# A change to a kernel

A Trainium2 kernel in raw Bass. Each change is traced through the code before it is run; then its result is given, and at the end why.

## The inputs

From the reference program:

~~~python
D_MODEL = 1024
BATCH = 1
SEQ = 128
DEPTH = 2
DEC_BATCH = 1
DEC_SEQ = 512
PAST_LEN = 128
GRID_W = 64
HEAD_DIM = 64
A_HEADS = 8
A_KV_HEADS = 2
WINDOW = 128
ATTN_BLOCK = 128
B_HEADS = 4
CONV_W = 5
GDN_CHUNK = 64
C_HEADS = 4
HGRN_CHUNK = 64
D_A = A_HEADS * HEAD_DIM
D_KV = A_KV_HEADS * HEAD_DIM
D_B = B_HEADS * HEAD_DIM
D_C = C_HEADS * HEAD_DIM
D_MIX = D_A + D_B + D_C
D_IN = (D_A + 2 * D_KV) + (4 * D_B + 4 * B_HEADS) + 5 * D_C
D_FF = 2816
N_EXPERTS = 8
TOP_K = 2
EXPERT_FF = 1024
ROPE_THETA = 10000.0
NORM_EPS = 1e-5
MASK_VALUE = -1e30
TINY = 1e-30
F32 = jnp.float32
kernel_name = 'hybrid_flow_backbone_step'
~~~

The reference program's inputs, by name, type and shape:

~~~text
x_prompt: float32 [1, 128, 1024]
x_sample: float32 [1, 512, 1024]
cache_k: float32 [1, 2, 128, 2, 64]
cache_v: float32 [1, 2, 128, 2, 64]
state_gdn: float32 [1, 2, 2, 4, 64, 64]
state_hgrn: float32 [1, 2, 2, 4, 64, 64]
c: float32 [1, 1024]
c_ctx: float32 [1024]
w_mod: float32 [2, 1024, 6144]
b_mod: float32 [2, 6144]
w_in: float32 [2, 1024, 3088]
conv_w: float32 [2, 5, 768]
attn_sink: float32 [2, 8]
gdn_a_log: float32 [2, 2, 4]
gdn_dt_bias: float32 [2, 2, 4]
gdn_norm_w: float32 [2, 64]
hgrn_lb: float32 [2, 2, 256]
hgrn_norm_w: float32 [2, 64]
w_out: float32 [2, 1024, 1024]
ln_g: float32 [2, 2, 1024]
ln_b: float32 [2, 2, 1024]
ffn_w1: float32 [1, 1024, 2816]
ffn_w3: float32 [1, 1024, 2816]
ffn_w2: float32 [1, 2816, 1024]
moe_router: float32 [1, 1024, 8]
moe_router_b: float32 [1, 8]
moe_w1: float32 [1, 8, 1024, 1024]
moe_w3: float32 [1, 8, 1024, 1024]
moe_w2: float32 [1, 8, 1024, 1024]
~~~

## The kernel

This version passes the check below. Parts that the changes do not touch are left out, as marked.

~~~python
from contextlib import ExitStack
import numpy as np
import concourse.bass as bass
from concourse import mybir
ALU = mybir.AluOpType
ACT = mybir.ActivationFunctionType
F32 = mybir.dt.float32
F16 = mybir.dt.float16
BF16 = mybir.dt.bfloat16
AX_X = mybir.AxisListType.X
P = 128
D = 1024
KT = D // P
LAT = 512
CTX = 128
NT = LAT + CTX
TT = NT // P
DEPTH = 2
# ... lines 19 to 21 left out
NE = 8
# ... lines 23 to 37 left out
ATT_SCALE = HD ** -0.5
# ... lines 39 to 41 left out
_WIDTH = [("ident", P), ("skip", 2), ("blk", P), ("rot", P), ("rev", 2 * P), ("am", 5 * P), ("tie", 64), ("mean", 1), ("tile", 17),
          ("gap", 4), ("hg", 2 * 8 * P), ("room", 2 * 8 * P), ("cos", LAT), ("sin", LAT), ("sel", 32),
          ("zero", D), ("near", 2 * 6 * 32), ("wide", 4 * 2 * 64), ("first", 3 * 64)]
# ... lines 45 to 51 left out
def constant_table():
# ... lines 53 to 88 left out
    put("wide", pairs[:, 1:5] * np.array([-1.0, 1.0, 1.0, 1.0]).reshape(1, 4, 1, 1))
# ... lines 90 to 94 left out
    before = np.where(b >= a, 0.0, -1e30)
    after = np.where(b <= a, 0.0, -1e30)
# ... lines 97 to 195 left out
def weight_plan():
    names, loops = [], {}
    for l in range(DEPTH):
        j = ["qa0", "qa1", "kv", "f0", "f1", "b0", "b1", "b2", "gb", "ba", "i", "gc", "qc"]
# ... lines 200 to 228 left out
def release(l, what):
    if what.startswith("wo"):
        return f"{l}.wo{2 * int(what[2]) + 1}"
    return f"{l}." + {"qa0": "q1", "qa1": "q3", "kv": "va", "b0": "b1", "b1": "b3", "b2": "b5",
                      "gb": "gb1", "ba": "ba", "f0": "f0b", "f1": "f1b", "i": "ib", "qc": "qc1", "gc": "gc1"}[what]
def backbone_kernel(nc, x_prompt, x_sample, cache_k, cache_v, state_gdn, state_hgrn, c, c_ctx, w_mod, b_mod, w_in,
# ... lines 235 to 237 left out
    PS, PS_BASE = psum_plan()
    WP, WP_BASE, WNAMES, SPLIT, SPLIT_BASE = weight_plan()
# ... lines 240 to 246 left out
    with ctx:
# ... lines 248 to 259 left out
        xT = sb("xT", [P, KT, NT])
# ... lines 261 to 274 left out
        modT = sb("modT", [P, DEPTH, 48, 2])
# ... lines 276 to 288 left out
        ps = ctx.enter_context(nc.psum_tensor("ps", [P, SLOTS, 1024], F32))
# ... lines 290 to 293 left out
        w13 = [over(f"w13_{i}", [P, 4096], a) for i, a in
               enumerate((ADDR["xT"], ADDR["xT"] + 16384, ADDR["wbuf"]))]
        w2m = [over(f"w2m_{i}", [P, 2048], a) for i, a in enumerate((ADDR["xT"] + 32768, ADDR["wbuf"] + 16384))]
# ... lines 297 to 312 left out
        dg = over("dg", [P, TT, 2, P], ADDR["xT"])
# ... lines 314 to 373 left out
        zmod = [mem(arena, KT * NT + D * i, KT, P) for i in range(2)]
# ... lines 375 to 431 left out
        LA, LNB, ZA, SP, LAP, EGL, GC, SB = (gates[:, i] for i in range(8))
# ... lines 433 to 436 left out
        sg = {n: sem(n) for n in (
            "act_chain dve_chain pool_chain "
            "c_in tab_in hg_in rope_in cache_in state_in out_done yt_out w_hi w_lo wr_hi wr_ready "
# ... lines 440 to 444 left out
            "near_in wide_ready ltc_ready tt_ready t5_act t6_act ah_clear centred sq_ready rstd_ready scaled xn_ready v_in v_exp "
# ... lines 446 to 469 left out
        class Lane:
            def __init__(self, eng, chain):
                self.eng, self.chain, self.made, self.took = eng, chain, {}, {}
            def do(self, ins, to=None):
                s = to or self.chain
                self.made[s] = self.made.get(s, 0) + 1
                ins.then_inc(sg[s], 1)
                self.eng.wait_ge(sg[s], self.made[s])
            def need(self, s, n=1):
                self.took[s] = self.took.get(s, 0) + n
                self.eng.wait_ge(sg[s], self.took[s])
# ... lines 481 to 491 left out
        def wpiece(slot, n=256):
            return wbuf[:, slot, 0:8 * n].rearrange("p (k n) -> p k n", k=KT)
        IN_PIECES = ["qa0", "qa1", "kv", "f0", "f1", "b0", "b1", "b2", "gb", "i", "gc", "qc"]
# ... lines 495 to 505 left out
        def split_parts(what):
            region, n, _ = split_of(what)
            return parts(region[:, 0:KT * n], KT, n)
# ... lines 509 to 528 left out
        PIECES = ((0, slice(0, 128)), (0, slice(128, 320)), (0, slice(320, LAT)), (1, slice(LAT, NT)))
# ... lines 530 to 539 left out
        def _(sp):
# ... lines 541 to 551 left out
            def freed(slot):
# ... lines 553 to 555 left out
                if what == "ffn":
                    sp.wait_ge(sg["w_lo"], SPLIT_BASE[l] + 3 * (SLABS[l] - 1) + slot + 1)
# ... lines 558 to 560 left out
                else:
                    sp.wait_ge(sg["w_lo"], SPLIT[f"{l}.{what}"] + 1)
            def fetch(name):
                slot, turn = WP[name]
# ... lines 565 to 567 left out
                dst = wpiece(slot)
# ... lines 569 to 582 left out
                elif what == "ba":
                    parts = [(wpiece(slot, 16), cols(w_in, OFF_BA, 16))]
# ... lines 585 to 590 left out
            def slab(l, w1, w3, w2, i):
                for slot, src, dst in ((0, w1, wpiece(0)), (1, w3, wpiece(1)),
                                       (2, w2, wbuf[:, 2, :].rearrange("p (t n) -> p t n", t=2))):
                    sp.wait_ge(sg["w_lo"], i * 3 + (SPLIT_BASE[l] + slot - 2))
                    sp.dma_start(dst, src).then_inc(w_full[slot], 64)
            blank = table[:, CONST_AT["zero"][0]:CONST_AT["zero"][0] + D]
            for l in range(DEPTH):
                lo = 0 if l == 0 else WNAMES.index("1.qa0")
                for name in WNAMES[lo:WNAMES.index(f"{l}.wo3") + 1]:
# ... lines 600 to 603 left out
                    if l and WNAMES.index(name) - lo < (MT + 1) // 2:
                        for j in range(MT)[2 * (WNAMES.index(name) - lo):][:2]:
# ... lines 606 to 648 left out
                sp.wait_ge(ps_free[slot], turn + 1)
                sp.dma_start(x1_rows[t * P:(t + 1) * P, :], x1tok[:, t % 4, :]).then_inc(sg["x1_out" if t else "x1_first"], 16)
            sp.wait_ge(sg["tiles_ready"], 1)
            owner, fresh = {}, {}
            for s in range(MS):
                if s + 4 < MS:
                    j = (s + 4) // MQ
                    if j not in owner:
                        owner[j] = sp.value_load(tile_e[0:1, j:j + 1], min_val=0, max_val=NE - 1)
                        fresh[j] = sp.value_load(tile_c[0:1, j:j + 1], min_val=0, max_val=1)
                    for p in range(2):
                        sp.wait_ge(sg["m_lo13"], 2 * s + p + 1)
                        stage(bass.ds(owner[j], 1), s + 4, p, fresh[j])
                if 4 <= s + 1 < MS:
                    sp.wait_ge(sg["m_lo2"], s - 2)
                    stage(bass.ds(owner[(s + 1) // MQ], 1), s + 1, 2, fresh[(s + 1) // MQ])
            sp.wait_ge(sg["m_lo2"], MS - 3)
            for i, src in enumerate((g2_rows[0], g2_rows[1], b_mod[1, 5 * D:6 * D], ln_g[1, 1], ln_b[1, 1])):
                sp.dma_start(rowg[:, i, :], src.partition_broadcast(P)).then_inc(sg["row_in"], 16)
            sp.wait_ge(sg["m_lo2"], MS - 2)
            sp.wait_ge(sg["x1_out"], 16 * (TT - 1))
            for t in range(TT):
                sp.dma_start(xr[:, t, :], x1_rows[t * P:(t + 1) * P, :]).then_inc(sg["xr_in"], 16)
            for t in range(TT):
                sp.wait_ge(sg["lnb_ready"], t + 1)
                dst, r = yo[t]
                sp.dma_start(dst[0, r:r + P, :], yg[:, 0, t, :]).then_inc(sg["yt_out"], 16)
            sp.wait_ge(sg["yt_out"], 16 * TT)
            sp.wait_ge(sg["out_done"], OUTS * DEPTH)
        @block.gpsimd
        def _(pool):
            L = Lane(pool, "pool_chain")
            g = nc.gpsimd
            def lower(l, what):
                L.need("w_hi")
                _, n, _ = split_of(what)
                L.do(g.tensor_tensor(split_parts(what)[1], wpiece(WP[f"{l}.{what}"][0], n), split_parts(what)[0],
                                     ALU.subtract), "w_lo")
            def send(l, S, dst):
                for f in range(2):
# ... lines 689 to 695 stand in the diff
                pool.dma_start(mem(arena, 4096, 2 * LAT), table[:, NRES:NRES + 2 * LAT]).then_inc(sg["rope_in"], 16)
                pool.dma_start(cachek[:, :], cache_k[0, l].rearrange("t g d -> t (g d)")).then_inc(sg["cache_in"], 16)
                pool.dma_start(cachev[:, :], cache_v[0, l].rearrange("t g d -> t (g d)")).then_inc(sg["cache_in"], 16)
                L.do(g.memset(mem(mix, 0, PADN), 0.0), "pad_zero")
                for what in IN_PIECES[2:9] + ["ba"] + IN_PIECES[9:]:
                    lower(l, what)
                if l == 0:
                    L.need("wr_hi")
                    L.do(g.tensor_tensor(wr2[1], wr[:, :, :], wr2[0], ALU.subtract), "wr_ready")
                L.done(f"{l}.kout")
                pool.dma_start(new_k[0, l].rearrange("t g d -> t (g d)"), koutb[:, :]).then_inc(sg["out_done"], 16)
                pool.dma_start(new_v[0, l].rearrange("t g d -> t (g d)"), va[:, 4, :]).then_inc(sg["out_done"], 16)
                L.full(f"{l}.qc1")
                L.do(g.memset(hT[:, 4:8, :], 0.0), "o_zero")
                L.need("conv_silu")
                L.do(g.tensor_tensor(sqb, cv[:, 0:4, :], cv[:, 0:4, :], ALU.mult), "l2_sq")
                for x, (n, t) in enumerate(units):
                    L.done(f"{l}.O{n}_{t}")
                    c = slice(n * P, (n + 1) * P)
                    L.do(g.tensor_copy(oa2[0][:, t, c], oat[x % 4]))
                    L.do(g.tensor_tensor(oa2[1][:, t, c], oat[x % 4], oa2[0][:, t, c], ALU.subtract), "oa_lo")
                L.need("lf_ready")
                L.done(f"{l}.gate")
                L.done(f"{l}.kv4")
                L.need("egl_ready")
                def values(n):
                    if n >= 2:
                        L.full(f"{l}.gs{n - 2}")
                    for d in range(2):
                        cc = chunk(d, n)
                        L.do(g.tensor_tensor(kd[n % 2][:, 256 * d:256 * d + 256].rearrange("p (h j) -> p h j", h=4),
                                             ktok[:, cc].rearrange("p (h j) -> p h j", h=4),
                                             EGL[:, d, 4 * cc:4 * cc + 4].unsqueeze(2).broadcast_to([P, 4, HD]), ALU.mult),
                             "kd_ready" if d else None)
                def decayed_keys(n):
                    L.need("eg_ready")
                    if n >= 3:
                        L.full(f"{l}.r{n - 3}")
                    for d in range(2):
                        cc = cv_col(chunk(d, n))
# ... lines 736 to 772 left out
                def lower_gates(n):
                    L.need("lp_hi")
                    for d in range(2):
                        L.do(g.tensor_tensor(lp[n % 2][1][:, d], lf[:, chunk(d, n), d * 256:(d + 1) * 256],
                                             lp[n % 2][0][:, d], ALU.subtract), "lp_lo" if d else None)
# ... lines 778 to 811 left out
                for what in OUT_PIECES:
                    lower(l, what)
# ... lines 814 to 819 left out
                def slab(i):
                    for j in range(3):
                        pool.wait_ge(sg["w_hi"], i * 3 + (sbase + j + 1))
                        v = parts(SPLIT_FFN[j], KT, 256)
                        g.tensor_tensor(v[1], wpiece(j), v[0], ALU.subtract).then_inc(sg["w_lo"], 1)
                    for t in range(2):
                        pool.wait_ge(sg["a_hi"], i * 2 + (A_BASE[l] + t + 1))
                        g.tensor_tensor(a2[1][:, t], gbuf[:, t], a2[0][:, t], ALU.subtract).then_inc(sg["a_lo"], 1)
                with pool.Fori(0, SLABS[0]) as s:
                    slab(s)
                L.made["w_lo"] = sbase + 3 * SLABS[l]
                L.took["w_hi"] = sbase + 3 * SLABS[l]
# ... lines 832 to 840 left out
            def rows_of(j):
                pool.dma_start(xg[:, j % 2, :], xs_rows[j * P:(j + 1) * P, :]).then_inc(xg_in[j % 2], 16)
            rows_of(1)
            for s in range(MS + 3):
                if s >= 6 and s % MQ == 2:
                    j = (s - 6) // MQ
                    pool.wait_ge(sg["m_yact"], j + 1)
                    pool.wait_ge(sg["m_ydve"], j + 1)
                    pool.dma_start(ys_rows[j * P:(j + 1) * P, :], yb[j % 2][:, :]).then_inc(ys_out[j % 2], 16)
                if s < MS:
                    pool.wait_ge(sg["m_ahi"], s + 1)
                    g.tensor_tensor(a16[:, s % 2, 1, :], aval[:, s % 2, :], a16[:, s % 2, 0, :],
                                    ALU.subtract).then_inc(sg["m_alo"], 1)
                if s % MQ == 0 and 2 <= s // MQ + 2 < MT:
                    j = s // MQ
                    pool.wait_ge(sg["m_xt"], j + 1)
                    rows_of(j + 2)
            pool.wait_ge(ys_out[0], 16 * ((MT + 1) // 2))
            pool.wait_ge(ys_out[1], 16 * (MT // 2))
            for t in range(TT):
                for i in range(2):
                    pool.indirect_dma_start(yg[:, i, t, :], None, ys_rows,
                                            bass.IndirectOffsetOnAxis(ap=slot_i[:, i, t:t + 1], axis=0),
                                            bounds_check=MT * P - 1, oob_is_err=False).then_inc(yg_in[t], 16)
        @block.scalar
        def _(act):
            L = Lane(act, "act_chain")
            a = nc.scalar
            def copy(dst, src, job=None, scale=1.0):
                ins = a.activation(dst, src, ACT.Copy, scale=scale)
                L.free(ins, job) if job else L.do(ins)
            def upper(l, what):
                slot, turn = WP[f"{l}.{what}"]
                _, n, before = split_of(what)
                act.wait_ge(w_full[slot], 64 * (turn + 1))
                L.do(a.activation(wpiece(slot, n), wpiece(slot, n), ACT.Copy, scale=WS))
                if before:
                    L.full(release(l, before))
                L.do(a.activation(split_parts(what)[0], wpiece(slot, n), ACT.Copy), "w_hi")
            def tokens_in(t):
# ... lines 881 to 886 stand in the diff
            par_in = [(rows[0:96, 0, :], b_mod.rearrange("l (t p) -> (l t) p", p=P)),
                      (rows[0:32, 1, :], ln_g.rearrange("l i (k p) -> (l i k) p", p=P)),
                      (rows[32:64, 1, :], ln_b.rearrange("l i (k p) -> (l i k) p", p=P)),
                      (rows[64:124, 1, :], conv_w.rearrange("l w (t p) -> (l w t) p", p=P))]
            par_in += [(rows[2 * i:2 * i + 2, 2, f * HD:(f + 1) * HD], w)
                       for i, w in enumerate((gdn_norm_w, hgrn_norm_w)) for f in range(2)]
            par_in += [(sink[:, :], attn_sink.rearrange("l h -> (l h)").partition_broadcast(P)),
                       (alog[:, :], gdn_a_log.rearrange("l d h -> (l d h)").partition_broadcast(P)),
                       (dtb[:, :], gdn_dt_bias.rearrange("l d h -> (l d h)").partition_broadcast(P)),
                       (lbrow.rearrange("p l n -> p (l n)"), hgrn_lb.rearrange("l d n -> (l d n)").partition_broadcast(P)),
                       (brr[:, :], moe_router_b[0].partition_broadcast(P)),
                       (wr[:, :, :], moe_router[0].rearrange("(k p) e -> p k e", p=P))]
            o, n = CONST_AT["sel"]
            par_in.append((sel, table[:, o:o + n]))
            assert len(par_in) == PAR_DMAS
            for o, i in par_in:
                act.dma_start(o, i).then_inc(sg["tab_in"], 16)
            L.free(a.activation(siluc[:, 0:16].rearrange("p (k g) -> p g k", g=2),
                                L.full("cT")[:, 0:16].rearrange("p (g k) -> p g k", g=2), ACT.Silu), "cT")
            s = L.full("par")
            copy(par[:, 0:96], s[:, 0:96])
            copy(par[:, P:P + 124], s[:, P:P + 124])
            copy(par[:, 2 * P:2 * P + 4], s[:, 2 * P:2 * P + 4], "par")
            upper(0, "qa0")
            tokens_in(0)
            for t in range(TT):
                if t + 1 < TT:
                    tokens_in(t + 1)
                upper_h(t)
            upper(0, "qa1")
            for l in range(DEPTH):
                J = lambda name: f"{l}.{name}"
                if l:
                    act.wait_ge(sg["out_done"], OUTS * l)
                for t in range(4):
                    if t == 2:
                        upper(l, "kv")
                    copy(qk[:, t, :], L.full(J(f"q{t}"))[:, 0:NT], J(f"q{t}"), IWS)
                upper(l, "f0")
                copy(qk[:, 4, :], L.full(J("ka"))[:, 0:NT], J("ka"), IWS)
                copy(va[:, :, :], L.full(J("va"))[:, 0:NT].rearrange("p (t n) -> p t n", t=TT), J("va"), IWS)
                upper(l, "f1")
                if l == 0:
                    L.need("lb_in")
                    L.do(a.activation(wr[:, :, :], wr[:, :, :], ACT.Copy, scale=WS))
# ... lines 932 to 934 left out
                for h in range(2):
                    for part, t0, t1 in (("a", 0, 4), ("b", 4, 5)):
                        j = J(f"f{h}{part}")
                        s = L.full(j)[:, 0:(t1 - t0) * 256].rearrange("p (t n) -> p t n", n=256)
                        L.free(a.activation(lf[:, t0:t1, h * 256:(h + 1) * 256], s, ACT.Exp, scale=-IWS), j)
                    upper(l, ("b0", "b1")[h])
                L.need("pad_zero")
                for t in range(6):
                    s = L.full(J(f"b{t}"))
                    L.do(a.activation(pad[:, t, 2:2 + LAT], s[:, 0:LAT], ACT.Copy, scale=IWS))
                    ins = a.activation(pad[:, t, 4 + LAT:4 + NT], s[:, LAT:NT], ACT.Copy, scale=IWS)
# ... lines 946 to 950 left out
                for t in range(2):
                    L.free(a.activation(gbc[:, t, :], L.full(J(f"gb{t}"))[:, 0:NT], ACT.Silu, scale=IWS), J(f"gb{t}"))
# ... lines 953 to 959 left out
                for t in range(2):
                    L.free(a.activation(gbc[:, 2 + t, :], L.full(J(f"gc{t}"))[:, 0:NT], ACT.Silu, scale=IWS), J(f"gc{t}"))
# ... lines 962 to 965 left out
                def exps(x):
# ... lines 967 to 972 left out
                    for f in range(2):
                        ins = a.activation(S[:, f, 0:w], s[:, f, 0:w], ACT.Exp, bias=sm[:, 2 + f:3 + f],
                                           scale=ATT_SCALE, accum_out=sm[:, 4 + f:5 + f])
# ... lines 976 to 983 left out
                def side(x):
# ... lines 985 to 988 left out
                    if x == 3:
                        L.need("ab_in")
                        for v in (SB, SP):
                            L.do(a.activation(v, v, ACT.Exp, scale=-1.0))
                            L.do(a.activation(v, v, ACT.Ln, bias=1.0), "ab_exp" if v is SP else None)
                    if 5 <= x < 9:
# ... lines 995 to 998 left out
                        L.free(a.activation(rsb[t % 2], L.full(j)[:, 0:CVW], ACT.Ln, bias=eps[:, 1:2]), j)
                        L.do(a.activation(rsb[t % 2], rsb[t % 2], ACT.Exp, scale=-0.5), "l2_r")
# ... lines 1001 to 1030 left out
                act.dma_start(near.rearrange("p d v i -> p (d v i)"),
                              table[:, CONST_AT["near"][0]:CONST_AT["wide"][0]]).then_inc(sg["near_in"], 16)
                act.dma_start(mem(wflat, 4608, 512), table[:, CONST_AT["wide"][0]:CONST_AT["first"][0]]).then_inc(sg["near_in"], 16)
# ... lines 1034 to 1055 left out
                def negate(dst, j, m, sign=-1.0):
                    s = L.full(j)[:, 0:m * dst.shape[2]].rearrange("p (m i) -> p m i", m=m)
                    L.free(a.activation(dst, s, ACT.Copy, scale=sign), j)
# ... lines 1059 to 1150 left out
                def wide(u):
                    n, x = divmod(u, 4)
                    L.done(J(f"A{u}"))
                    s = ps[:, 2 + u % 2].rearrange("p (f i) -> p f i", f=2)[:, :, 192:320]
                    if u == 0:
                        L.need("ah_clear")
                    if n >= 2:
                        L.full(J(f"hs{n - 2}"))
                    for i, (kr, w, qr) in enumerate(wide_blocks(x // 2)):
                        L.do(a.activation(AH[n % 2][kr:kr + w, x:x + 5:4, qr:qr + w], s[kr:kr + w, :, qr:qr + w], ACT.Copy),
                             "wide_ready" if i == 2 else None)
# ... lines 1162 to 1166 left out
                def roots(r, s, j=None):
                    ins = a.activation(r, s, ACT.Ln, scale=1.0 / HD, bias=eps[:, 0:1])
                    L.free(ins, j) if j else L.do(ins)
                    L.do(a.activation(r, r, ACT.Exp, scale=-0.5), "rs_ready")
                keys(0)
                decays(1)
                for u in range(UNITS):
# ... lines 1174 to 1176 left out
                    if x == 0 and n:
                        place(n - 1)
                    if x == 0 and n < 4:
                        keys(n + 1)
                    wide(u)
                    if x == 2 and n < 3:
                        upper_gates(n + 2)
                    if u == 1:
                        roots(ors, L.full(J("rs0"))[:, 0:NT], J("rs0"))
                    if u == 3:
                        L.need("o_ready")
                        roots(ors, L.full(J("rs1"))[:, 0:NT], J("rs1"))
                        L.do(a.activation(og2[0][:, 0], hT[:, 4, :], ACT.Copy), "om_hi")
                    if u == 5:
                        L.need("o_ready")
                        L.do(a.activation(og2[0][:, 1], hT[:, 5, :], ACT.Copy), "om_hi")
                    if u == 18:
                        L.full(J("hs3"))
                        upper(l, "wo0")
                place(4)
                s = L.full(J("rsL"))
                roots(orsL[0], s[:, 0:LAT])
                roots(orsL[1], s[:, LAT:2 * LAT], J("rsL"))
                for t in range(2):
                    L.need("o_ready")
                    L.do(a.activation(oh2[0][:, t, 0:LAT], hT[:, 6 + t, 0:LAT], ACT.Copy), "om_hi")
                act.wait_ge(sg["ke_ready"], UNITS * (l + 1))
                act.wait_ge(sg["qb_ready"], UNITS * (l + 1))
                upper(l, "wo1")
                L.need("oc_ready")
                L.do(a.activation(osqC, hT[:, 6:8, LAT:NT], ACT.Square), "oc_sq")
                roots(orsC, L.full(J("rsC"))[:, 0:2 * P].rearrange("p (t i) -> p t i", t=2), J("rsC"))
                L.need("o_ready")
                L.do(a.activation(oh2[0][:, :, LAT:NT], hT[:, 6:8, LAT:NT], ACT.Copy), "om_hi")
                for what in OUT_PIECES[2:]:
                    upper(l, what)
                def norm(i):
                    z, r = nbuf[l % 2], mrstd[:, :] if l % 2 else rstd
                    at, _ = norm_of(l, i)
                    def root(v):
# ... lines 1217 to 1228 stand in the diff
                        L.done(J(f"mean{i}")) if v == 3 else L.need("centred")
                        L.do(a.activation(z[:, :, c], xT[:, :, c], ACT.Square), "sq_ready")
                    square(0)
                    square(1)
# ... lines 1233 to 1244 stand in the diff
                    continue
                base, sbase = PS_BASE[l], SPLIT_BASE[l]
                def weights(i, first=False):
                    for j, (bank, k) in enumerate(((1, -2), (3, -2), (3, 0))):
                        act.wait_ge(w_full[j], i * 64 + 64 * (WP_BASE[l][j] + 1))
                        a.activation(wpiece(j), wpiece(j), ACT.Copy, scale=WS).then_inc(sg["w_scaled"], 1)
                        act.wait_ge(sg["w_scaled"], i * 3 + (3 * A_BASE[l] // 2 + j + 1))
                        if first:
                            L.full(J("wo3"))
                        else:
                            act.wait_ge(ps_full[bank], i * 3 + (base[bank] + k))
                        a.activation(parts(SPLIT_FFN[j], KT, 256)[0], wpiece(j), ACT.Copy).then_inc(sg["w_hi"], 1)
                def hidden(i):
                    for t in range(2):
                        act.wait_ge(ps_full[t], i * 3 + (base[t] + 1))
                        a.activation(gbuf[:, t], ps[:, t, 0:NT], ACT.Silu, scale=IWS).then_inc(ps_free[t], 1)
                    for t in range(2):
                        act.wait_ge(ps_free[2 + t], i * 3 + (base[2 + t] + 1))
                        a.activation(a2[0][:, t], gbuf[:, t], ACT.Copy).then_inc(sg["a_hi"], 1)
                    act.wait_ge(sg["a_lo"], i * 2 + (A_BASE[l] + 2))
                weights(0, True)
                norm(1)
                hidden(0)
                with act.Fori(1, SLABS[0]) as s:
                    weights(s)
                    hidden(s)
                L.made["w_hi"] = sbase + 3 * SLABS[l]
                act.preload_act_table_set("natural_log_exp_and_others")
                for i, what in enumerate(("qa0", "qa1")):
                    b = 2 * i + 1
                    act.wait_ge(ps_full[b], 3 * (SLABS[l] - 1) + base[b] + 1)
                    upper(l + 1, what)
                norm(2)
            def rows_h(t):
                copy(htok[:, t, :].bitcast(F16), L.full(f"1.ht{t}").bitcast(F16), f"1.ht{t}")
            def rows_x(t):
                if t == 4:
                    act.wait_ge(sg["x1_first"], 16)
                copy(x1tok[:, t % 4, :], L.full(f"1.xk{t}"), f"1.xk{t}")
            for t in range(TT):
# ... lines 1285 to 1289 left out
            def upper13(s, pieces=(0, 1)):
                for p in pieces:
# ... lines 1292 to 1296 left out
                    a.activation(quarter(s, p)[0], staged(s, p), ACT.Copy, scale=WS).then_inc(sg["m_hi13"], 1)
            def upper2(s):
# ... lines 1299 to 1303 left out
                a.activation(w2p[s % 2][0], staged(s, 2), ACT.Copy, scale=WS).then_inc(sg["m_hi2"], 1)
# ... lines 1305 to 1319 left out
            for s in range(MS + 3):
                if s >= 6 and s % MQ == 2:
# ... lines 1322 to 1325 left out
                    a.activation(yb[j % 2][:, 0:512], bank[6], ACT.Copy, scale=IWS).then_inc(sg["m_yact"], 1)
# ... lines 1327 to 1330 left out
                if s < MS:
# ... lines 1332 to 1334 left out
                    a.activation(sgate[:, s % 2, :], bank[s % 2][:, 0:256], ACT.Silu, scale=IWS).then_inc(sg["m_silu"], 1)
# ... lines 1336 to 1344 left out
            for t in range(TT):
                for i in range(2):
                    L.do(a.activation(dg[:, t, i], ident, ACT.Copy, scale=tq[:, 1 + i, t:t + 1]), "dg_ready" if i else None)
            for t in range(TT):
                st = lnst[:, t]
                act.wait_ge(sg["lnv_ready"], t + 1)
                L.do(a.activation(yg[:, 1, t, :], yg[:, 0, t, :], ACT.Square, bias=st[:, 12:13], accum_out=st[:, 13:14]))
                L.do(a.activation(st[:, 14:15], st[:, 13:14], ACT.Ln, scale=1.0 / D, bias=eps[:, 0:1]))
                a.activation(st[:, 14:15], st[:, 14:15], ACT.Exp, scale=-0.5).then_inc(sg["lnr_ready"], 1)
        def route(L, v_, tt, ts, stt, residual, J):
# ... lines 1355 to 1359 left out
            tt(tq[:, 0], top[:, :, 1], top[:, :, 0], ALU.subtract, to="v_in")
            le = lg.unsqueeze(3).broadcast_to([P, TT, NE, NE])
            lo = lg.unsqueeze(2).broadcast_to([P, TT, NE, NE])
            tt(ggt, lo, le, ALU.is_gt)
            tt(geq, lo, le, ALU.is_equal)
# ... lines 1365 to 1398 left out
            tt(ends, firsts, tiles, ALU.add)
            tt(cmp, t128.unsqueeze(2).broadcast_to([P, MT, NE]), ends.unsqueeze(1).broadcast_to([P, MT, NE]), ALU.is_ge)
            L.do(v_.tensor_reduce(tilef, cmp, AX_X, ALU.add))
            ts(tilef, tilef, float(NE - 1), ALU.min)
            L.do(v_.tensor_copy(tile_e[:, 0:MT], tilef))
            tt(cmp[:, 1:MT, 0], tilef[:, 1:MT], tilef[:, 0:MT - 1], ALU.not_equal)
            L.do(v_.tensor_copy(tile_c[:, 1:MT], cmp[:, 1:MT, 0]), "tiles_ready")
            L.need("v_exp")
            ts(tq[:, 1], tq[:, 0], 1.0, ALU.add)
            L.do(v_.reciprocal(tq[:, 1], tq[:, 1]))
            tt(tq[:, 2], tq[:, 0], tq[:, 1], ALU.mult, to="gates_ready")
        @block.vector
        def _(dve):
            L = Lane(dve, "dve_chain")
            v_ = nc.vector
            def tt(o, x, y, op, to=None, job=None):
                ins = v_.tensor_tensor(o, x, y, op)
                L.free(ins, job) if job else L.do(ins, to)
            def ts(o, x, s1, op0, s2=None, op1=ALU.bypass, to=None, job=None):
                ins = v_.tensor_scalar(o, x, s1, s2, op0, op1)
                L.free(ins, job) if job else L.do(ins, to)
            def stt(o, x, s, y, op0, op1, to=None, job=None):
                ins = v_.scalar_tensor_tensor(out=o, in0=x, scalar=s, in1=y, op0=op0, op1=op1)
                L.free(ins, job) if job else L.do(ins, to)
            L.do(v_.memset(eps[:, 0:1], 1e-5))
            L.do(v_.memset(eps[:, 1:2], 1e-6))
            L.do(v_.memset(siluc[:, 16:48], 0.0), "pad_cols")
            def mod_row(l, i):
                j = f"{l}.mp{i}"
                L.free(v_.transpose(modrow[:, (i % 4) * 256:(i % 4 + 1) * 256], L.full(j)[:, 0:256]), j)
            for i in range(4):
                mod_row(0, i)
            dve.wait_ge(sg["tab_in"], 16 * (1 + PAR_DMAS))
            dve.wait_ge(sg["c_in"], 48)
            L.do(v_.tensor_copy(identb, ident))
            L.do(v_.tensor_copy(edges, am.rearrange("p (e i) -> p e i", e=5)[:, 1:4:2]))
            tt(lbt[:, :], lbrow[:, 0], lbrow[:, 1], ALU.max)
            tt(lbrow[:, 0], lbrow[:, 0], lbt[:, :], ALU.subtract)
            tt(lbrow[:, 1], lbrow[:, 1], lbt[:, :], ALU.subtract, to="lb_in")
            L.done("par")
            def modulate(l, shift, scale):
# ... lines 1440 to 1448 stand in the diff
                    tt(h2[1][:, :, c], zmod[t % 2], h2[0][:, :, c], ALU.subtract, to="h_ready")
                scaled(0)
                for t in range(TT):
# ... lines 1452 to 1457 stand in the diff
                at = P + (l * 2 + i - 1) * KT
                g, b = par[:, at:at + KT], par[:, 32 + at:32 + at + KT]
                gain = modT[:, ml, scale:scale + KT, :]
                tt(lnm[n][:, 0], gain, g.unsqueeze(2).broadcast_to([P, KT, 2]), ALU.mult)
                tt(lnm[n][:, 1], gain, b.unsqueeze(2).broadcast_to([P, KT, 2]), ALU.mult)
                tt(lnm[n][:, 1], lnm[n][:, 1], modT[:, ml, shift:shift + KT, :], ALU.add)
                for o, v in enumerate((g, b)):
                    ts(lnr[:, n, o], v, 1.0 if l % 2 else ALPHA, ALU.mult)
            def norm(l, i):
                n, _ = norm_of(l, i)
                z, r = nbuf[l % 2], mrstd[:, :] if l % 2 else rstd
                j = f"{l}.mean{i}"
                s = L.full(j)
                def wide(v, c):
                    return v[:, c].unsqueeze(1).broadcast_to([P, KT, c.stop - c.start])
# ... lines 1473 to 1484 stand in the diff
                    tt(h2[1][:, :, c], z[:, :, c], h2[0][:, :, c], ALU.subtract, to="h_ready")
                for v, (_, c) in enumerate(PIECES):
                    tt(xT[:, :, c], xT[:, :, c], wide(s, c), ALU.subtract, to="centred", job=j if v == 3 else None)
                scale(0)
                modulated(0)
                scale(1)
                lower(0)
                modulated(1)
                scale(2)
                scale(3)
                lower(1)
                modulated(3)
                lower(2)
                lower(3)
                residual(l, i, range(4 if l % 2 else KT))
            def residual(l, i, ks):
                n, _ = norm_of(l, i)
                for k in ks:
                    ts(xT[:, k, :], xT[:, k, :], lnr[:, n, 0, k:k + 1], ALU.mult, lnr[:, n, 1, k:k + 1], ALU.add,
                       to="x_ready" if l % 2 and k == KT - 1 else None)
            def mod_chunk(l, c):
                j = f"{l}.mt{c}"
                M = modT[:, l, 8 * c:8 * c + 8, :]
                s = L.full(j)[:, 0:16].rearrange("p (t g) -> p t g", g=2)
                b = par[:, 48 * l + 8 * c:48 * l + 8 * c + 8].unsqueeze(2).broadcast_to([P, 8, 2])
                tt(M, s, b, ALU.add, job=j)
                if c % 3 == 1:
                    ts(M, M, 1.0, ALU.add, to=None)
                if c % 3 == 2:
                    ts(M, M, IWS, ALU.mult)
            def row_of(job):
                mod_row(*mod_piece(MOD_AT[job]))
            def chunk_of(k):
                lm, i = mod_piece(4 * k)
                mod_chunk(lm, i // 4)
            mod_chunk(0, 0)
            for i in range(4, 8):
                mod_row(0, i)
            mod_chunk(0, 1)
            for l in range(DEPTH):
# ... lines 1525 to 1541 left out
                else:
# ... lines 1543 to 1547 left out
                    tt(lf, lf, tmp, ALU.subtract)
# ... lines 1549 to 1589 left out
                def scores(x):
# ... lines 1591 to 1599 left out
                    tt(sm[:, 6:8], snk, sm[:, 0:2], ALU.subtract, to="sm_in")
# ... lines 1601 to 1608 left out
                def side(x):
                    if x == 3:
                        L.need("f_ln")
                        if l == 0:
                            stt(lfd, lfd, -1.0, lf2, ALU.mult, ALU.subtract, to="lf_ready")
                        else:
                            tt(lfd, lfd, lf2, ALU.add, to="lf_ready")
                    if x == 5:
                        L.need("ab_exp")
                        stt(LNB, LNB, 0.0, SB, ALU.min, ALU.subtract)
# ... lines 1619 to 1622 left out
                        tt(la2[1], LA, la2[0], ALU.subtract, to="la_ready")
# ... lines 1624 to 1628 left out
                    if x == 16:
                        s = L.full(J("gate"))[:, 0:80].rearrange("p (d k n) -> p d k n", d=2, k=2)
                        tt(GC, s[:, :, 0], LNB, ALU.subtract)
# ... lines 1632 to 1660 left out
                wide = lambda j: L.full(J(j)).rearrange("p (m i) -> p m i", m=8)
                def differences(n):
                    s = wide(f"grow{n}")
                    for d in range(2):
                        gg = gate_of(GC, d, chunk(d, n)).unsqueeze(3).broadcast_to([P, 2, 2, P])
                        tt(per_dir(DM, d), per_dir(s, d), gg, ALU.subtract, job=J(f"grow{n}") if d else None)
# ... lines 1667 to 1683 left out
                def first_tiles(n):
# ... lines 1685 to 1691 left out
                    tt(Tt, eye64.unsqueeze(1).broadcast_to([P, 8, 64]), Tt, ALU.subtract)
# ... lines 1693 to 1699 left out
                def remainder(n):
# ... lines 1701 to 1705 left out
                    for d in range(2):
                        tt(four_(rest[:, 256 * d:256 * d + 256]), four_(vtok[:, chunk(d, n)]),
                           s[:, :, 128 * d:128 * d + 128].rearrange("p f (r v) -> p r f v", r=2), ALU.subtract,
# ... lines 1709 to 1784 left out
                def lower(lo, o, hi):
                    L.need("om_hi")
                    tt(lo, o, hi, ALU.subtract, to="om_lo")
                for u in range(UNITS):
# ... lines 1789 to 1795 left out
                    if u in (4, 6):
                        t = u // 2 - 2
                        lower(og2[1][:, t], hT[:, 4 + t, :], og2[0][:, t])
# ... lines 1799 to 1814 left out
                for t in range(2):
                    lower(oh2[1][:, t, lat], hT[:, 6 + t, lat], oh2[0][:, t, lat])
# ... lines 1817 to 1819 left out
                lower(oh2[1][:, :, last], hT[:, 6:8, last], oh2[0][:, :, last])
# ... lines 1821 to 1823 left out
                for m in range(KT):
                    s = L.full(J(f"wo{m}"))
                    for g, a0, a1 in groups:
                        stt(xT[:, m, a0:a1], s[:, a0:a1], modT[:, l, 16 + m, g:g + 1], xT[:, m, a0:a1], ALU.mult, ALU.add,
# ... lines 1828 to 1848 left out
                for m in range(KT):
                    for g, a0, a1 in groups:
                        stt(xT[:, m, a0:a1], yacc[:, m, a0:a1], modT[:, l, 40 + m, g:g + 1], xT[:, m, a0:a1], ALU.mult, ALU.add)
                slab(end)
                for m in range(KT):
# ... lines 1854 to 1856 left out
                    for g, a0, a1 in groups:
                        ins = v_.scalar_tensor_tensor(out=xT[:, m, a0:a1], in0=ps[:, b, a0:a1], scalar=modT[:, l, 40 + m, g:g + 1],
                                                      in1=xT[:, m, a0:a1], op0=ALU.mult, op1=ALU.add)
# ... lines 1860 to 1864 left out
            def lower13(s, pieces=(0, 1)):
                for p in pieces:
                    dve.wait_ge(sg["m_hi13"], 2 * s + p + 1)
                    q = quarter(s, p)
                    v_.scalar_tensor_tensor(out=q[1], in0=staged(s, p), scalar=WS, in1=q[0], op0=ALU.mult,
                                            op1=ALU.subtract).then_inc(sg["m_lo13"], 1)
            def lower2(s):
                dve.wait_ge(sg["m_hi2"], s + 1)
                q = w2p[s % 2]
                v_.scalar_tensor_tensor(out=q[1], in0=staged(s, 2), scalar=WS, in1=q[0], op0=ALU.mult,
                                        op1=ALU.subtract).then_inc(sg["m_lo2"], 1)
# ... lines 1876 to 1927 left out
            def scale(t):
                stt(xr[:, t, :], yg[:, 0, t, :], lnst[:, t, 12:13], rowg[:, 3, :], ALU.add, ALU.mult)
            def shift(t):
# ... lines 1931 to 1933 left out
            for t in range(TT):
                scale(t)
                if t + 1 < TT:
                    combine(t + 1)
                shift(t)
        @block.tensor
        def _(pe):
# ... lines 1941 to 1949 left out
            def piece(name):
                slot, turn = WP[name]
                pe.wait_ge(w_full[slot], 64 * (turn + 1))
                return wpiece(slot)
            def mm(o, w, x, first=True, last=True):
                return mm_(o, w, x, start=first, stop=last, skip_group_check=True)
            def wide(s, w, x, first, last):
                mm(s[:, 0:LAT], w, x[:, 0:LAT], first, last)
                return mm(s[:, LAT:NT], w, x[:, LAT:NT], first, last)
            def split_piece(l, what):
                pe.wait_ge(sg["w_lo"], SPLIT[f"{l}.{what}"] + 1)
                return split_parts(what)
            def three(s, w, x, first, last):
                wide(s, w[0], x[0], first, False)
                wide(s, w[0], x[1], False, False)
                return wide(s, w[1], x[0], False, last)
            def project(l, what, job, lo, x):
                w = split_piece(l, what)
                s = open_(job)
                for k in range(KT):
                    ins = three(s, [v[:, k, lo:lo + P] for v in w], [v[:, k] for v in x], k == 0, k == KT - 1)
# ... lines 1971 to 2027 left out
            for l in range(DEPTH):
# ... lines 2029 to 2032 left out
                for t, ins in enumerate(by_pieces(s, w, [c for _, c in PIECES] if l else tiles_of)):
# ... lines 2034 to 2042 left out
                for t in range(2, 4):
                    project(l, "qa1", J(f"q{t}"), (t % 2) * P, h2)
                project(l, "kv", J("ka"), 0, h2)
                w = split_piece(l, "kv")
                def tokens(job, w, cols, tiles):
                    s = open_(job)
                    lo, hi = cols
                    n = hi - lo
                    for i, t in enumerate(tiles):
                        for k in range(KT):
                            for a_, b_ in ((0, 0), (0, 1), (1, 0)):
                                ins = mm(s[:, i * n:(i + 1) * n], h2[a_][:, k, t * P:(t + 1) * P], w[b_][:, k, lo:hi],
# ... lines 2055 to 2413 left out
                for u in range(UNITS):
# ... lines 2415 to 2442 left out
                    if u in (1, 2):
# ... lines 2444 to 2446 left out
                        close(wide(s, blk, osq[:, u - 1], True, True), J(f"rs{u - 1}"))
# ... lines 2448 to 2455 left out
                def mixer(m, ks, cols):
                    w = split_piece(l, f"wo{m // 2}")
                    lo, s = (m % 2) * P, ps[:, PS[J(f"wo{m}")][0]]
                    for k in ks:
                        for i, o in ((0, 0), (0, 1), (1, 0)):
                            for c in cols:
                                ins = mm(s[:, c], w[i][:, k, lo:lo + P], mixed(o, k)[:, c], k + i + o == 0, (k, i) == (KT - 1, 1))
# ... lines 2463 to 2480 left out
                def average(i, k):
# ... lines 2482 to 2486 left out
                    return wide(s, mean, xT[:, k], k == 0, k == KT - 1)
                def variance(i):
                    z = nbuf[l % 2]
                    for v, (_, c) in enumerate(PIECES):
# ... lines 2491 to 2511 left out
                def slab(i, first=False, last=False):
                    for j in range(4):
                        if j % 2 == 0:
                            pe.wait_ge(sg["w_lo"], i * 3 + (sbase + j // 2 + 1))
                        pe.wait_ge(ps_free[j], i * 3 + base[j])
                        w = parts(SPLIT_FFN[j // 2], KT, 256)
                        if first and j < 2:
                            if j == 0:
                                pe.wait_ge(ps_free[1], base[1])
                                for t, ins in enumerate(by_pieces([ps[:, t] for t in range(2)], w, [c for _, c in PIECES])):
# ... lines 2522 to 2527 left out
                    pe.wait_ge(sg["w_lo"], i * 3 + (sbase + 3))
# ... lines 2529 to 2555 left out
            def to_rows_x(t):
                s = open_(f"1.xk{t}")
                for k in range(KT):
                    ins = tr_(s[:, k * P:(k + 1) * P], xT[:, k, t * P:(t + 1) * P], ident)
# ... lines 2560 to 2694 left out
~~~

## The check

Each version is built for the chip and then run in the instruction-level simulator with its race detector on. The run must end, and the outputs must be finite and agree with the reference within bounds. A version can fail by a data race, a semaphore race, a deadlock, NaN or inf, wrong values, a read of memory that it has not written, or a refusal by the build. The simulator fills memory that was never written with NaN and refuses most reads of bytes that still belong to an earlier tile.

## Change 1, to the kernel above

~~~diff
--- before.py
+++ after.py
@@ -689,7 +689,12 @@
                     pool.dma_start(heads_of(dst[0, l], f), head(S, f)).then_inc(sg["out_done"], 16)
             for l in range(DEPTH):
                 lower(l, "qa0")
-                lower(l, "qa1")
+                if l == 0:
+                    L.need("w_hi")
+                    pool.wait_ge(sg["w_lo"], 2)
+                    L.made["w_lo"] += 1
+                else:
+                    lower(l, "qa1")
                 L.need("h_ready", 8 if l else TT)
                 if l:
                     pool.wait_ge(sg["out_done"], OUTS * l)
@@ -881,6 +886,10 @@
                 copy(xT[:, :, t * P:(t + 1) * P], L.full(f"xt{t}").rearrange("p (k i) -> p k i", k=KT), f"xt{t}")
             def upper_h(t):
                 L.need("scaled")
+                g = t // 4
+                for k in range(5, KT):
+                    L.do(a.activation(zmod[t % 2][:, k], xT[:, k, t * P:(t + 1) * P], ACT.Identity,
+                                      scale=modT[:, 0, KT + k, g:g + 1], bias=modT[:, 0, k, g:g + 1]))
                 L.do(a.activation(h2[0][:, :, t * P:(t + 1) * P], zmod[t % 2], ACT.Copy), "hi_ready")
             act.dma_start(crows[0:8, :], c[0].rearrange("(k p) -> k p", p=P)).then_inc(sg["c_in"], 16)
             act.dma_start(crows[8:16, :], c_ctx.rearrange("(k p) -> k p", p=P)).then_inc(sg["c_in"], 16)
@@ -1217,12 +1226,14 @@
                         j, c = J(f"var{i}{'abcd'[v]}"), PIECES[v][1]
                         L.free(a.activation(r[:, c], L.full(j)[:, 0:c.stop - c.start], ACT.Ln, bias=eps[:, 0:1]), j)
                         L.do(a.activation(r[:, c], r[:, c], ACT.Exp, scale=-0.5), "rstd_ready")
-                    def upper_of(v):
+                    def modulated(v, ks):
                         g_, c = PIECES[v]
                         L.need("scaled")
-                        for k in range(KT) if v == 2 else ():
+                        for k in ks:
                             L.do(a.activation(z[:, k, c], xT[:, k, c], ACT.Identity, scale=lnm[at][:, 0, k, g_:g_ + 1],
                                               bias=lnm[at][:, 1, k, g_:g_ + 1]))
+                    def upper_of(v):
+                        c = PIECES[v][1]
                         L.do(a.activation(h2[0][:, :, c], z[:, :, c], ACT.Copy), "hi_ready")
                     def square(v):
                         c = PIECES[v][1]
@@ -1233,12 +1244,19 @@
                     root(0)
                     square(2)
                     root(1)
+                    modulated(0, range(4, KT))
+                    L.need("scaled")
                     upper_of(0)
                     square(3)
                     root(2)
+                    modulated(1, range(4, KT))
                     root(3)
-                    for v in range(1, 4):
-                        upper_of(v)
+                    L.need("scaled")
+                    upper_of(1)
+                    modulated(2, range(KT))
+                    upper_of(2)
+                    L.need("scaled")
+                    upper_of(3)
                 if l % 2:
                     L.do(a.activation(id16[:, :], ident, ACT.Copy), "id_ready")
                     norm(1)
@@ -1440,9 +1458,9 @@
                 def scaled(t):
                     L.done(f"xt{t}")
                     g = t // 4
-                    for k in range(KT):
+                    for k in range(5):
                         ts(zmod[t % 2][:, k], xT[:, k, t * P:(t + 1) * P], modT[:, l, scale + k, g:g + 1], ALU.mult,
-                           modT[:, l, shift + k, g:g + 1], ALU.add, to="scaled" if k == KT - 1 else None)
+                           modT[:, l, shift + k, g:g + 1], ALU.add, to="scaled" if k == 4 else None)
                 def lower(t):
                     c = slice(t * P, (t + 1) * P)
                     L.need("hi_ready")
@@ -1452,6 +1470,11 @@
                     if t + 1 < TT:
                         scaled(t + 1)
                     lower(t)
+                dve.wait_ge(sg["w_lo"], 1)
+                dve.wait_ge(sg["w_hi"], 2)
+                hi, lo = split_parts("qa1")
+                v_.tensor_tensor(lo, wpiece(WP["0.qa1"][0]), hi, ALU.subtract).then_inc(sg["w_lo"], 1)
+                dve.wait_ge(sg["w_lo"], 2)
                 ts(xT[:, :, :], xT[:, :, :], ALPHA, ALU.mult)
             def norm_rows(l, i):
                 n, (shift, scale, ml) = norm_of(l, i)
@@ -1473,12 +1496,13 @@
                 def scale(v):
                     c = PIECES[v][1]
                     L.need("rstd_ready")
-                    tt(xT[:, :, c], xT[:, :, c], wide(r, c), ALU.mult, to="scaled" if v == 2 else None)
+                    tt(xT[:, :, c], xT[:, :, c], wide(r, c), ALU.mult, to="scaled" if v < 3 else None)
                 def modulated(v):
                     g, c = PIECES[v]
-                    for k in range(KT):
+                    n_k = KT if v == 3 else 4
+                    for k in range(n_k):
                         ts(z[:, k, c], xT[:, k, c], lnm[n][:, 0, k, g:g + 1], ALU.mult, lnm[n][:, 1, k, g:g + 1], ALU.add,
-                           to="scaled" if k == KT - 1 else None)
+                           to="scaled" if k == n_k - 1 else None)
                 def lower(v):
                     c = PIECES[v][1]
                     L.need("hi_ready")
~~~

### Trace

1. The diff, hunk by hunk.
 - Pool, start of layer: for l = 0 `lower(l, "qa1")` becomes `L.need("w_hi")`, a wait on `w_lo` >= 2 and `L.made["w_lo"] += 1`.
 - ACT `upper_h`: three added Identity activations per tile, k = 5..7, reading `xT` and `modT` and writing `zmod[t % 2]`.
 - ACT `norm`: `upper_of` splits into `modulated(v, ks)` and a bare copy, with explicit needs of `scaled`.
 - ACT `norm`, order: pieces 0 and 1 take k = 4..7 on ACT, and piece 2 takes all eight.
 - DVE `scaled(t)`: k = 0..4 only, with `scaled` raised at k = 4.
 - DVE after the tile loop: the low part of 0.qa1 is computed here and raises `w_lo`.
 - DVE `norm`: `scale` raises `scaled` for v < 3, and `modulated` covers four k for v = 0, 1 and eight for v = 3.

2. The weight hand-over. On Pool, `lower(0, "qa0")` takes `w_hi` = 1 and raises `w_lo` to 1. Pool then needs `w_hi` >= 2 and waits for `w_lo` >= 2. DVE does `dve.wait_ge(sg["w_lo"], 1)`, `dve.wait_ge(sg["w_hi"], 2)`, the subtraction with `.then_inc(sg["w_lo"], 1)`, then waits for 2. Can the two increments arrive in the other order and let PE read qa0's low part early? DVE issues its increment only after seeing 1, which only Pool's qa0 supplies. Pool's third increment (kv) follows its wait for 2. Increments 1, 2 and 3 are therefore totally ordered across the engines. `made` goes 1, 2, then 3 at kv, so Pool's own waits keep exact values. `took["w_hi"]` is 2, as before.

3. Does DVE's wait for `w_hi` >= 2 close a cycle? ACT raises it in `upper(0, "qa1")`, which comes after all five `upper_h(t)`. Each of those needs one `scaled`, and DVE has issued all five before the end of its loop. Its `lower(t)` calls need `hi_ready` only from those same `upper_h` calls. `upper` also waits for `w_full`, fed by the weight DMA, and perhaps for a release. `split_of` is left out, but the same ACT call stood at the same place, and DVE adds only the stop behind the tile loop. A release of 0.qa1 on q1, if one exists, would need PE to finish q1 from qa0's low part (Pool, already at 1) and from `h_ready`, which DVE has fully raised by then. PE needs no DVE work after the loop for that on any printed line. No cycle is visible.

4. Operands of the moved subtraction: `wpiece(WP["0.qa1"][0])`, default n = 256, against `split_parts("qa1")`, whose order is high, low. Pool's version used index [1] as output and [0] as subtrahend, which matches `hi, lo`. ACT scaled the piece in place and waited, then raised `w_hi`, so DVE reads finished bytes. The printed wait for reusing a slot is `w_lo` >= SPLIT + 1, and the piece reader is PE with the same form. For qa1 this is 2, now raised by the DVE instruction itself on completion. Both inputs lie in SBUF from partition 0, so quadrants agree. Closed.

5. Is `modulate` run only for layer 0, given its hard-wired names? `L.need("h_ready", 8 if l else TT)` on Pool gives 5 for layer 0 and 8 for layer 1, that is two norms of four pieces. ACT also calls `norm(2)` at the end of layer 0 to make layer 1's h. A single modulate call fits both.

6. Tile split in `upper_h`. DVE writes k = 0..4 and ACT 5..7, so all eight are covered. ACT reads `modT[:, 0, KT + k, g]` as scale and `modT[:, 0, k, g]` as bias. `mod_chunk` puts chunk c at 8c, adds 1 where c % 3 == 1, and later code uses 16 + m as a gate, so chunk 1 is the scale and chunk 0 the shift. Both chunks are made by DVE before the loop, and each DVE op waits for its own completion. ACT's `L.need("scaled")` therefore orders the read.

7. Is `xT` tile t written when ACT reads it? ACT's copy frees job `xt{t}`; whether `free` waits on ACT itself is in omitted lines. DVE does `L.done(f"xt{t}")` before raising `scaled`, and ACT needs that. The read-after-write on ACT's own queue is thus covered through DVE; the Trainium skill (VectorE page) measured a ScalarE accumulator output read stale by the next op on the same engine with no semaphore between.

8. Reuse of `zmod[t % 2]`. For t = 2, ACT writes slots 5..7 of `zmod[0]` while DVE might still read tile 0. DVE order is scaled(0), scaled(1), lower(0), scaled(2), lower(1). The `scaled` increment for tile 2 comes after lower(0) completes, so ACT's write waits for it. DVE's own write of k = 0..4 follows lower(0), which needed ACT's `hi_ready` for tile 0. Last tile t = 4, g = 1: the same pattern over tile 2. The final `ts(xT, xT, ALPHA)` follows lower(4), hence ACT's last read of `xT`.

9. `norm` counts, relative to its start. DVE raises `scaled` as: scale(0) 1, modulated(0) 2, scale(1) 3, modulated(1) 4, scale(2) 5, modulated(3) 6. scale(3) raises none. ACT needs: modulated(0) 1, explicit 2, upper_of(0); modulated(1) 3, explicit 4, upper_of(1); modulated(2) 5, upper_of(2); explicit 6, upper_of(3). Each need meets its intended producer, and both sides total 6, so the next norm starts level.

10. Deadlock in that order? DVE scale(1) needs the second `rstd_ready`; ACT does root(1) before modulated(0). DVE lower(0) needs upper_of(0), which needs only 2. DVE scale(2) needs root(2), placed before ACT's modulated(1). DVE scale(3) needs root(3), which follows ACT's modulated(1); that needs 3, raised before. DVE lower(1) needs upper_of(1), at 4. DVE modulated(3) follows lower(1), and lower(2) needs upper_of(2), at 5. square(3) needs the mean job done, whose freeing op DVE issued with the centring before scale(0). Everything advances.

11. Bytes in `norm`. Does a write of `z` meet PE's variance read? ACT's modulated(0) follows root(0), which took `L.full` of var a, so PE finished that piece; pieces 1 and 2 likewise with roots 1 and 2. ACT and DVE write disjoint k (4..7 and 0..3) of pieces 0 and 1. upper_of(0) reads DVE's half after need 2 and its own after the `L.do` waits. Piece 3 has `n_k = KT`, fully on DVE. DVE's lower(v) reads after `hi_ready`. `xT` is read by ACT after `scale(v)`; `residual` overwrites it only after lower(3), hence after ACT's last Identity.

12. `lnm` is read by ACT earlier than before. DVE's norm body goes straight from scale(0) to its own modulated(0) with no write of `lnm` between, so the rows must exist before scale(0) raises 1. The index `at` comes from the same `norm_of`.

13. Legality: Identity with [P, 1] scale and bias already ran for piece 2. The Trainium skill (ScalarE page) lists identity with a 1-ULP budget and puts such cheap functions in every table set, so mixing it with Ln and Exp gives right values. No space is added.

14. No fault was found. Another consumer of `scaled` in omitted lines would disturb the counts, but none is printed. The riskiest new access is the DVE write of qa1's low part on a semaphore shared with Pool; `dve.wait_ge(sg["w_lo"], 1)` and Pool's `pool.wait_ge(sg["w_lo"], 2)` close it. The forecast is that this version passes.

Verdict before the run: it passes the check (chance of passing: 87 in 100).

### Result

The version passed the check. It also gave the right result on a Trainium2 chip.

## Why change 1 passed

A near version failed with a semaphore race:

~~~text
SemaphoreRace: DVE (I-7945) increments semaphore 123:w_lo from 1 to 2 and is not ordered after SP (I-135)'s wait for it >= 1, which can be met by Pool (I-2209) (incremented it to 1) and also by this update: on hardware the wait may pass after either.
~~~

From that version to this one:

~~~diff
--- before.py
+++ after.py
@@ -1471,4 +1471,5 @@
                         scaled(t + 1)
                     lower(t)
+                dve.wait_ge(sg["w_lo"], 1)
                 dve.wait_ge(sg["w_hi"], 2)
                 hi, lo = split_parts("qa1")
~~~

The most fragile change is that `w_lo` now has two incrementing engines. Pool's `lower(l, "qa0")` makes it 1, DVE's subtraction for qa1 makes it 2, and Pool's kv makes it 3. Readers such as `sp.wait_ge(sg["w_lo"], SPLIT[f"{l}.{what}"] + 1)` take the bare count as a piece name.

`dve.wait_ge(sg["w_lo"], 1)` keeps DVE's increment behind Pool's first, and `pool.wait_ge(sg["w_lo"], 2)` keeps Pool's third behind DVE's. Each value then has one source.

The near version lacked only the DVE wait. `dve.wait_ge(sg["w_hi"], 2)` orders DVE behind ACT's two high parts, not behind Pool. The message says SP's wait for >= 1 could be met by Pool's increment or by DVE's. On such a schedule SP could refill a slot whose qa0 values Pool had not yet subtracted; that damage was not run. The rule about ambiguous increments comes from the message, and the missing order from the code.

The `scaled` counts also hold: each `norm` raises six and takes six, with ACT and DVE writing disjoint k in the two pieces they share. The full version also gave the right result on the chip.

The trace in hindsight. The forecast was right. Step 2 decided it, with the order 1, 2, 3 on `w_lo`; it worried about PE, while the near run's message names SP as the waiter, and the same line covers both. Recounted, step 9's six increments and six needs agree, and so do the 5 and 8 of step 5. Step 3 rested on the omitted `split_of`, step 12 on the omitted call that fills `lnm`, and step 14 on unprinted users of `scaled`. The passing run shows no deadlock and no fault from any of these in this program.

To carry over. When one increment of a counting semaphore moves to another engine, check that the new engine waits for the previous count on that same semaphore and that the old engine waits for the new one before its next increment, unless the increment in question is ordered after each wait that does not count it. A wait on a different semaphore orders it only if the earlier incrementer stands behind that one.
